# Phase-1 attention/convolution schedule: order of softmax steps and value stores, first convolution tap moved to ScalarE, timing of VectorE's dense evacuation

A Trainium2 kernel in raw Bass, reviewed for correctness before it was run.

## The reference

~~~python
import jax, jax.numpy as jnp
from jax import lax
import numpy as np
D_MODEL = 1024
BATCH = 1
SEQ = 1024
DEPTH = 1
DEC_BATCH = 8
DEC_SEQ = 8
PAST_LEN = 1024
PAGE_SIZE = 128
D_CONV = D_MODEL // 2
CONV_WIDTH = 3
N_HEADS = 8
HEAD_DIM = 64
D_ATT = N_HEADS * HEAD_DIM
D_FF = 4 * D_MODEL
Q_BLOCK = 128
RMS_EPS = 1e-6
SB_BIAS_INIT = -8.0
SPLIT_POINTS = (D_CONV, 2 * D_CONV, 3 * D_CONV,
                3 * D_CONV + D_ATT, 3 * D_CONV + 2 * D_ATT, 3 * D_CONV + 3 * D_ATT,
                3 * D_CONV + 3 * D_ATT + D_MODEL)
D_IN = 3 * D_CONV + 3 * D_ATT + 2 * D_MODEL
kernel_name = "hybrid_shortconv_stickbreaking_step"
def rmsnorm(x, w):
    xf = x.astype(jnp.float32)
    y = xf * lax.rsqrt(jnp.mean(xf * xf, axis=-1, keepdims=True) + RMS_EPS)
    return (y * w.astype(jnp.float32)).astype(x.dtype)
def stick_breaking_block(q, k, v, bias, q_pos, k_pos):
    z = (jnp.einsum('bhqd,bhkd->bhqk', q, k).astype(jnp.float32) * (HEAD_DIM ** -0.5)
         + bias.astype(jnp.float32)[None, :, None, None])
    causal = k_pos[None, :] < q_pos[:, None]
    log_beta = jax.nn.log_sigmoid(z)
    log_stay = jnp.where(causal, log_beta - z, 0.0)
    log_after = lax.cumsum(log_stay, axis=3, reverse=True) - log_stay
    w = jnp.where(causal, jnp.exp(log_beta + log_after), 0.0)
    return jnp.einsum('bhqk,bhkd->bhqd', w.astype(v.dtype), v)
def sb_prompt(q, k, v, bias):
    B, S = q.shape[0], q.shape[1]
    nb = S // Q_BLOCK
    qb = q.reshape(B, nb, Q_BLOCK, N_HEADS, HEAD_DIM).transpose(1, 0, 3, 2, 4)
    kt = k.transpose(0, 2, 1, 3)
    vt = v.transpose(0, 2, 1, 3)
    k_pos = jnp.arange(S)
    def one_block(args):
        q_blk, i = args
        q_pos = i * Q_BLOCK + jnp.arange(Q_BLOCK)
        return stick_breaking_block(q_blk, kt, vt, bias, q_pos, k_pos)
    o = lax.map(one_block, (qb, jnp.arange(nb)))
    return o.transpose(1, 0, 3, 2, 4).reshape(B, S, D_ATT)
def sb_sample(q, k_new, v_new, k_past, v_past, bias):
    B, L = q.shape[0], q.shape[1]
    P = k_past.shape[1]
    kt = jnp.concatenate([k_past, k_new], axis=1).transpose(0, 2, 1, 3)
    vt = jnp.concatenate([v_past, v_new], axis=1).transpose(0, 2, 1, 3)
    q_pos = P + jnp.arange(L)
    k_pos = jnp.arange(P + L)
    o = stick_breaking_block(q.transpose(0, 2, 1, 3), kt, vt, bias, q_pos, k_pos)
    return o.transpose(0, 2, 1, 3).reshape(B, L, D_ATT)
def hybrid_layer(x, conv_prev, k_past, v_past, norm1_w, w_in, conv_w, w_proj_conv,
                 w_proj_attn, att_bias, w_out, norm2_w, w_up, w_down):
    B, L = x.shape[0], x.shape[1]
    h = rmsnorm(x, norm1_w)
    proj = h @ w_in
    b_g, c_g, u, q, k, v, gate_conv, gate_att = jnp.split(proj, SPLIT_POINTS, axis=-1)
    cu = c_g * u
    cu_full = jnp.concatenate([conv_prev, cu], axis=1)
    conv = sum(conv_w[j] * cu_full[:, j:j + L] for j in range(CONV_WIDTH))
    y_conv = (b_g * conv) @ w_proj_conv
    new_conv = cu_full[:, L:]
    q = q.reshape(B, L, N_HEADS, HEAD_DIM)
    k = k.reshape(B, L, N_HEADS, HEAD_DIM)
    v = v.reshape(B, L, N_HEADS, HEAD_DIM)
    if k_past is None:
        o = sb_prompt(q, k, v, att_bias)
    else:
        o = sb_sample(q, k, v, k_past, v_past, att_bias)
    y_att = o @ w_proj_attn
    merged = jax.nn.sigmoid(gate_conv) * y_conv + jax.nn.sigmoid(gate_att) * y_att
    x = x + merged @ w_out
    f = rmsnorm(x, norm2_w) @ w_up
    x = x + jnp.square(jax.nn.relu(f)) @ w_down
    return x, new_conv, k, v
def setup_inputs(seed: int = 0) -> dict:
    key = jax.random.key(seed)
    ks = jax.random.split(key, 20)
    n_pages = PAST_LEN // PAGE_SIZE
    n_used = DEC_BATCH * n_pages
    n_pool = n_used + n_used // 4
    f32 = jnp.float32
    x_prompt = jax.random.normal(ks[0], (BATCH, SEQ, D_MODEL), f32)
    x_sample = jax.random.normal(ks[1], (DEC_BATCH, DEC_SEQ, D_MODEL), f32)
    cache_k = jax.random.normal(ks[2], (DEPTH, n_pool, PAGE_SIZE, N_HEADS, HEAD_DIM), f32)
    cache_v = jax.random.normal(ks[3], (DEPTH, n_pool, PAGE_SIZE, N_HEADS, HEAD_DIM), f32)
    state_conv = jax.random.normal(ks[4], (DEPTH, DEC_BATCH, CONV_WIDTH - 1, D_CONV), f32)
    page_table = jax.random.permutation(ks[5], n_pool)[:n_used].astype(jnp.int32).reshape(DEC_BATCH, n_pages)
    norm1_w = 1.0 + 0.02 * jax.random.normal(ks[6], (DEPTH, D_MODEL), f32)
    w_in = jax.random.normal(ks[7], (DEPTH, D_MODEL, D_IN), f32) * D_MODEL ** -0.5
    conv_w = jax.random.normal(ks[8], (DEPTH, CONV_WIDTH, D_CONV), f32) * CONV_WIDTH ** -0.5
    w_proj_conv = jax.random.normal(ks[9], (DEPTH, D_CONV, D_MODEL), f32) * D_CONV ** -0.5
    w_proj_attn = jax.random.normal(ks[10], (DEPTH, D_ATT, D_MODEL), f32) * D_ATT ** -0.5
    att_bias = SB_BIAS_INIT + 0.1 * jax.random.normal(ks[16], (DEPTH, N_HEADS), f32)
    w_out = jax.random.normal(ks[11], (DEPTH, D_MODEL, D_MODEL), f32) * D_MODEL ** -0.5
    norm2_w = 1.0 + 0.02 * jax.random.normal(ks[12], (DEPTH, D_MODEL), f32)
    w_up = jax.random.normal(ks[13], (DEPTH, D_MODEL, D_FF), f32) * D_MODEL ** -0.5
    w_down = jax.random.normal(ks[14], (DEPTH, D_FF, D_MODEL), f32) * D_FF ** -0.5
    norm_f_w = 1.0 + 0.02 * jax.random.normal(ks[15], (D_MODEL,), f32)
    return {"x_prompt": x_prompt, "x_sample": x_sample, "cache_k": cache_k, "cache_v": cache_v,
            "state_conv": state_conv, "page_table": page_table, "norm1_w": norm1_w, "w_in": w_in,
            "conv_w": conv_w, "w_proj_conv": w_proj_conv, "w_proj_attn": w_proj_attn,
            "att_bias": att_bias, "w_out": w_out,
            "norm2_w": norm2_w, "w_up": w_up, "w_down": w_down, "norm_f_w": norm_f_w}
def reference(x_prompt, x_sample, cache_k, cache_v, state_conv, page_table, norm1_w, w_in,
              conv_w, w_proj_conv, w_proj_attn, att_bias, w_out, norm2_w, w_up, w_down, norm_f_w):
    Bp, S = x_prompt.shape[0], x_prompt.shape[1]
    Bd = x_sample.shape[0]
    n_pages = page_table.shape[1]
    xp, xs = x_prompt, x_sample
    kp_l, vp_l, cp_l, ks_l, vs_l, cs_l = [], [], [], [], [], []
    for l in range(DEPTH):
        w = (norm1_w[l], w_in[l], conv_w[l], w_proj_conv[l], w_proj_attn[l], att_bias[l],
             w_out[l], norm2_w[l], w_up[l], w_down[l])
        conv0 = jnp.zeros((Bp, CONV_WIDTH - 1, D_CONV), xp.dtype)
        xp, cp, kp, vp = hybrid_layer(xp, conv0, None, None, *w)
        kp_l.append(kp.reshape(Bp, S // PAGE_SIZE, PAGE_SIZE, N_HEADS, HEAD_DIM))
        vp_l.append(vp.reshape(Bp, S // PAGE_SIZE, PAGE_SIZE, N_HEADS, HEAD_DIM))
        cp_l.append(cp)
        k_past = cache_k[l][page_table].reshape(Bd, n_pages * PAGE_SIZE, N_HEADS, HEAD_DIM)
        v_past = cache_v[l][page_table].reshape(Bd, n_pages * PAGE_SIZE, N_HEADS, HEAD_DIM)
        xs, cs, kn, vn = hybrid_layer(xs, state_conv[l], k_past, v_past, *w)
        ks_l.append(kn)
        vs_l.append(vn)
        cs_l.append(cs)
    y_prompt = rmsnorm(xp, norm_f_w)
    y_sample = rmsnorm(xs, norm_f_w)
    return (y_prompt, y_sample, jnp.stack(kp_l), jnp.stack(vp_l), jnp.stack(cp_l),
            jnp.stack(ks_l), jnp.stack(vs_l), jnp.stack(cs_l))
_drawn_inputs = setup_inputs
def setup_inputs(seed=0):
    import zlib
    import numpy as np
    out = dict(_drawn_inputs(seed))
    spreads = {}
    factors = {'cache_k': 5.94,
     'cache_v': 4.694,
     'w_proj_attn': 4.687,
     'att_bias': 8.0,
     'norm2_w': 3.39,
     'norm_f_w': 2.846}
    for name, (base, spread) in spreads.items():
        noise = np.random.default_rng([zlib.crc32(name.encode()), seed]).standard_normal(out[name].shape)
        drawn = base * np.exp(spread * noise) if base else spread * noise
        out[name] = __import__('jax').numpy.asarray(drawn.astype(out[name].dtype))
    for name, factor in factors.items():
        out[name] = (out[name] * factor).astype(out[name].dtype)
    return out
~~~

## The kernel before

This version passed the check below.

Parts that the change does not touch are left out, as marked.

~~~python
from contextlib import ExitStack
import collections
import concourse.bass as bass
from concourse import mybir
F32 = mybir.dt.float32
F32R = mybir.dt.float32r
I32 = mybir.dt.int32
ALU = mybir.AluOpType
ACT = mybir.ActivationFunctionType
P = 128
EPS = 1e-6
Z_MAX = 40.0
MASKED = -1e30
Q, K, V, C, U, B = range(6)
GRAN = 4
N_CONST = 2
N_COLS_IN = 6
N_EARLY, N_STEPS = 5, 78
CONV_STEPS = 7
def ds(start, size):
    return bass.ds(start, size)
def hybrid_layer(nc, x_prompt, x_sample, cache_k, cache_v, state_conv, page_table, norm1_w, w_in, conv_w,
                 w_proj_conv, w_proj_attn, att_bias, w_out, norm2_w, w_up, w_down, norm_f_w,
                 y_prompt, y_sample, k_prompt, v_prompt, conv_prompt, k_sample, v_sample, conv_sample):
    _, SEQ, D = x_prompt.shape
    NSEQ, NEW, _ = x_sample.shape
    _, N_POOL, PAGE, NH, HD = cache_k.shape
    N_PAGES = page_table.shape[1]
    DC = state_conv.shape[3]
    D_FF = w_up.shape[2]
    SMP = NSEQ * NEW
    NTOK = SEQ + SMP
    KT = D // P
    NB = SEQ // P
    NPAIR = NH * HD // P
    PAST = N_PAGES * PAGE
    KEYS = PAST + SMP
    NQ = D_FF // D
    NITER = NSEQ // 2
    assert PAGE == P and 2 * HD == P and DC == NPAIR * P and NB == 8 and PAST == 8 * P and 2 * NEW * NSEQ == P
    CH = [(0, 364), (364, 728), (728, NTOK)]
    COL = {Q: 3 * DC, K: 3 * DC + D // 2, V: 3 * DC + D, C: DC, U: 2 * DC, B: 0}
    COL_GC, COL_GA = 3 * DC + 3 * NH * HD, 3 * DC + 3 * NH * HD + D
# ... lines 44 to 58 left out
    with ctx:
        cursor = [(nc.sbuf_base + 31) // 32 * 32]
        def place(name, shape, dt, at=None):
            size = 4
            for n in shape[1:]:
# ... lines 64 to 75 left out
        N_OLD = 2 * NSEQ
        N_END = 2 + 2 * NSEQ
        AT_CW = NPAIR * N_OLD
        AT_W2 = AT_CW + 3 * NPAIR
        N_COL = AT_W2 + KT
# ... lines 81 to 89 left out
        WIDE = KT * NTOK
# ... lines 91 to 105 left out
        CW = 364
# ... lines 107 to 109 left out
        CWB = -(-4 * CW // 32) * 32
        XIN = r4 + 4 * NTOK + CWB
# ... lines 112 to 115 left out
        END = max(XIN + 4 * (NB + 1) * P, r4 + 4 * CWB + 4 * NTOK, r4 + 8 * NTOK)
        assert END <= nc.sbuf_usable_end
        gb = [place(f"gb{s}", [P, NTOK], F32, r3 + s * 4 * NTOK) for s in range(KT)]
        gates = nc.dram_tensor("gates", [2 * KT, P, NTOK], F32, kind="Internal").ap()
        NY = 3
# ... lines 121 to 128 left out
        NV = 2 + SEQ + NSEQ * (2 + NEW)
        NZ, NT = 4, 2
# ... lines 131 to 146 left out
        TILE = 4 * NEW
# ... lines 148 to 163 left out
        ps = ctx.enter_context(nc.psum_tensor("ps", [P, 8 * 512], F32))
        X_BANK = [2 + 2 * (b % 3) for b in range(NB + 1)]
        def bank(b, a=0, e=512):
            return ps[:, b * 512 + a:b * 512 + e]
        ZB, TURN, AVB = 3, 5, 7
        SUM = (2, 7)
        credits = []
        def sem(name, credit=0):
            s = ctx.enter_context(nc.semaphore(name))
# ... lines 173 to 230 left out
        f_turned, f_squared, f_root, f_rec, y_made = (sem(n) for n in ("f_turned", "f_squared", "f_root", "f_rec", "y_made"))
        y_out = [sem(f"y_out{s}") for s in range(NY)]
        UNITS = 2 * NB
        UNIT = [(h, t) for top in range(NB - 1, 0, -2) for h in range(2) for t in (top, top - 1)]
        def width(u):
            return (UNIT[u][1] + 1) * P
        def groups(u):
            n = width(u) // P
            return [(a, min(a + GRAN, n)) for a in range(0, n, GRAN)]
        def has(u):
            return 0 <= u < UNITS
        def is_pair_end(u):
            return has(u) and u % 2 == 1
        order = []
        def unit_slot(i, n, fill):
            if has(n + 1):
                order.append(("logits", i, n + 1))
            if has(n):
                order.append(("softplus", i, n))
            if has(n - 1):
                order.append(("suffix", i, n - 1))
            if has(n - 3):
                order.extend(("low", i, n - 3, j) for j in range(len(groups(n - 3))))
            if has(n + 1):
                order.append(("cap", i, n + 1))
            if has(n - 1):
                order.append(("weights", i, n - 1))
            if is_pair_end(n - 4):
                order.append(("out", i, n - 4))
            fill()
            if is_pair_end(n - 3):
                order.extend(("av", i, n - 3, j) for j in range(len(groups(n - 3))))
            if has(n - 2):
                order.extend(("turn", i, n - 2, j) for j in range(len(groups(n - 2))))
        FIRST, LAST = 2, UNITS + 3
        TAIL = UNITS - 1
        N_LATE = 8
        AHEAD = 0.95
        def work(n):
            return 4 * P + sum(width(u) for u in (n + 1, n - 1, n - 2, n - 3) if has(u))
        def nothing():
            pass
        def head_pair(i):
            dense = iter([(k, c) for k in range(6) for c in range(3)])
            late, taps = [], []
            upto = TAIL - 1
            total = sum(work(n) for n in range(FIRST, upto + 1))
            def dense_step():
                order.append(("dense", i, *next(dense)))
            def dense_halves(n):
                if taps:
                    order.append(taps.pop(0))
                seen = sum(work(m) for m in range(FIRST, n + 1))
                while n >= FIRST and len(late) < 2 * N_LATE and seen * 2 * N_LATE >= (len(late) + 1) * total * AHEAD:
                    half = len(late) % 2
                    chunk = next(dense) if half == 0 else late[-1][2:]
                    late.append((("first_half", "second_half")[half], i, *chunk))
                    if late[-1][0] == "first_half" and chunk == (B, 1):
                        order.extend(taps)
                        taps.clear()
                    order.append(late[-1])
                    if late[-1][0] == "first_half" and chunk == (B, 0):
                        taps.extend(("conv", i, w) for w in range(3))
            for n in range(5):
                dense_step()
                if i:
                    unit_slot(i - 1, TAIL + n, nothing)
            dense_step()
            dense_step()
            order.append(("k_out", i, 0))
            unit_slot(i, -1, nothing)
            dense_step()
            order.extend([("k_out", i, 1), ("k_out", i, 2)])
            unit_slot(i, 0, nothing)
            dense_step()
            order.append(("v_out", i, 0))
            unit_slot(i, 1, nothing)
            dense_step()
            order.extend([("v_out", i, 1), ("v_out", i, 2)])
            for n in range(FIRST, upto + 1):
                unit_slot(i, n, lambda: dense_halves(n))
            assert next(dense, None) is None and not taps
        N_GATE = 2 * 3 * 2 * KT
        gate_half = iter([("gate", t, c, half) for t in range(2 * KT) for c in range(3) for half in range(2)])
        def gate_chunk():
            order.append(next(gate_half))
            order.append(next(gate_half))
        for i in range(NPAIR):
            head_pair(i)
        for n in range(TAIL, LAST + 1):
            gate_chunk()
            unit_slot(NPAIR - 1, n, nothing)
        order.append(("p1_end",))
        order.extend(("load", "k", 0, g) for g in range(GRAN))
        BEGIN = 2 * (LAST + 1 - TAIL) + 3
        starts = [BEGIN, BEGIN + 10, BEGIN + 27, BEGIN + 44]
        chain = [starts[1], starts[2], starts[3], starts[3] + 17]
        beside = collections.defaultdict(list)
        for j in range(NITER):
            for t in range(4 * GRAN):
                h = starts[j] + (t // 2 if j == 0 else t)
                beside[h].append(("page", j, t))
                if t % GRAN == GRAN - 1:
# ... lines 334 to 337 left out
        for j in range(NITER):
# ... lines 339 to 341 left out
            at = chain[j]
            beside[at].extend([("s_new", j), ("s_cap", j)])
            beside[at + 1].append(("s_softplus", j))
            beside[at + 2].append(("s_suffix", j))
# ... lines 346 to 362 left out
        S_TURNS = [e for e in order if e[0] in ("page", "s_turn_w", "s_new", "s_out")]
        s_no = {e: n for n, e in enumerate(S_TURNS)}
        TURNS = [e for e in order if e[0] in ("k_out", "v_out", "turn")]
        turn_no = {e: n for n, e in enumerate(TURNS)}
        W_TURNS = [e for e in order if e[0] == "turn"]
        w_no = {e: n for n, e in enumerate(W_TURNS)}
        AVS = [e for e in order if e[0] == "av"]
# ... lines 370 to 373 left out
        N_DENSE = 18
        P1_DENSE = NPAIR * N_DENSE
        def chunk_read(eng, i, k, c):
            if k in (V, C):
                eng.wait_ge(dense_copied, i * 6 + 3 * (k - V) + c + 1)
            else:
                eng.wait_ge(dense_free, i * 12 + 3 * (k if k < V else k - 2) + c + 1 + 3)
        def bank_free(eng, i, k, c):
            if k == Q:
                eng.wait_ge(dense_free, i * 12 + c + 1)
            else:
                chunk_read(eng, i, k - 1, c)
        def by_dve(t):
            return t % 2 == 1
        def kct_copied(eng, j, t):
            if by_dve(t):
                eng.wait_ge(kct_dve, j * (2 * GRAN) + (t + 1) // 2)
            else:
                eng.wait_ge(kct_act, j * (2 * GRAN) + t // 2 + 1)
        def kct_free(eng, j, t):
            group = j * GRAN + t // GRAN
            if group >= 2:
                eng.wait_ge(logits_done, group - 1)
        def key_use(j):
            return 0 if j == 0 else 2 * j - 1
        def value_use(j):
            return 2 * NITER - 1 if j == NITER - 1 else 2 * j + 2
        def gate_no(e):
            return 3 * e[1] + e[2]
        def apart(eng):
            eng.sem_inc(passed, 1)
        def p1_over(eng):
            eng.wait_ge(o_made, NPAIR * NB)
            eng.wait_ge(dense_free, 12 * NPAIR + 3)
            eng.wait_ge(turned_used, len(AVS))
            for s in range(2):
                eng.wait_ge(stage_out[s], 48 * NPAIR + 1)
        block = ctx.enter_context(nc.Block())
        @block.sync
        def _(sp_):
            def weight_tile(slot, views, wait):
                sp_.wait_ge(w_split, wait)
                apart(sp_)
                dst = blocks(raw[slot])
                for half, view in enumerate(views):
                    sp_.dma_start(dst[:, half * 4:half * 4 + 4, :], view).then_inc(raw_in[slot], 16)
            def halves(w, k0, col):
                return [w[:, k0 + 4 * s:k0 + 4 * s + 4, ds(col, P)] for s in range(2)]
            sp_.dma_start(w1b[:, :], norm1_w.to_broadcast([P, D])).then_inc(w1_in, 16)
            for b in range(0, NB, 2):
                sp_.dma_start(blocks(xr, D)[:, b:b + 2, :], xp[:, b:b + 2, :]).then_inc(x_in[b // 2], 16)
            sp_.dma_start(xr[0:SMP, NB * D:(NB + 1) * D], xs).then_inc(x_in[NB // 2], 16)
            def store_rows(i, tile, j):
# ... lines 427 to 609 left out
        def _(pe):
            mm, tr = nc.tensor.matmul, nc.tensor.transpose
            def product(out, w, lo_w, ks, mov_h, mov_l, cols, first=True, last=True):
                n = len(ks)
                for a, k in enumerate(ks):
# ... lines 615 to 635 left out
            def turn_bank(e):
                n = turn_no[e]
                if n >= 2:
# ... lines 639 to 641 left out
                    else:
                        pe.wait_ge(stage_made, was[1] * 6 + 3 * (was[0] == "v_out") + was[2] + 1)
                return TURN + n % 2
            def s_turn_bank(e):
# ... lines 646 to 834 left out
            base = 6 * NPAIR + 3 * KT + 2
            def plain_tile(slot, tile_no, first_step, mov_h, mov_l, ready=None):
                pe.wait_ge(w_split, tile_no)
                for c in range(3):
# ... lines 839 to 894 left out
        def _(act):
            A = nc.scalar.activation
# ... lines 897 to 904 left out
            def root(b):
# ... lines 906 to 912 left out
                act.wait_ge(x_squared, b + 1)
                A(r[0:n, 1:2], r[0:n, 0:1], ACT.Sqrt, scale=1.0 / D, bias=eps[0:n, 0:1]).then_inc(x_root, 1)
            root(0)
            root(1)
            act.wait_ge(cols_turned, 1)
            A(ends[:, 0:AT_CW], bank(0, 0, AT_CW), ACT.Copy).then_inc(cols_made, 1)
            A(cols[:, :], bank(0, AT_CW, N_COL), ACT.Copy).then_inc(cols_made, 1)
            for b in range(NB + 1):
                if b + 2 <= NB:
                    root(b + 2)
                n, at = (P if b < NB else SMP), X_BANK[b] * 512
                act.wait_ge(x_turned, b + 1)
                A(blocks(xh, NTOK)[:, :, b * P:b * P + n], blocks(ps[:, at:at + D])[:, :, 0:n], ACT.Copy).then_inc(xh_done, 1)
            act.wait_ge(xl_done, NB + 1)
            act.wait_ge(consts_in, 16 * N_CONST)
            def evac(i, d):
# ... lines 929 to 931 left out
                if k in (Q, K):
                    act.wait_ge(dense_done, i * N_DENSE + d + 1)
                    A((qh, kh)[k][:, a:z], bank(d % 3, 0, z - a), ACT.Copy, scale=HD ** -0.5 if k == Q else 1.0).then_inc(evac_hi, 1)
                elif k == V:
                    if d % 3 == 0:
                        act.wait_ge(dense_free, i * 12 + 3)
                    act.wait_ge(dense_done, i * N_DENSE + d + 1)
                    A(vcu[:, a:z], bank(d % 3, 0, z - a), ACT.Copy).then_inc(dense_copied, 1)
                elif k == C:
                    act.wait_ge(dense_done, i * N_DENSE + d + 1)
                    apart(act)
                    A(br[:, ds(i * NTOK + a, z - a)], bank(d % 3, 0, z - a), ACT.Copy).then_inc(dense_copied, 1)
            def gate_evac(d):
                t, (a, z) = d // 3, CH[d % 3]
                if d % 3 == 0 and t >= 2:
                    act.wait_ge(gate_out[t % 2], 16 * (t // 2))
                act.wait_ge(gate_done, d + 1)
                A(gst[t % 2][:, a:z], bank(d % 2, 0, z - a), ACT.Copy).then_inc(gate_free, 1)
            act.preload_act_table_set("natural_log_exp_and_others")
            for e in order:
                if e[0] in ("dense", "first_half"):
                    d = e[1] * N_DENSE + 3 * e[2] + e[3]
                    if d > 0:
                        evac((d - 1) // N_DENSE, (d - 1) % N_DENSE)
                elif e[0] == "gate":
                    d = gate_no(e)
                    if e[3] == 0:
                        if d == 0:
                            evac(NPAIR - 1, N_DENSE - 1)
                        else:
                            gate_evac(d - 1)
                elif e[0] in ("k_out", "v_out"):
                    i = e[1]
                    m = 3 * (e[0] == "v_out") + e[2]
                    s = m % 2
                    act.wait_ge(turn_full, turn_no[e] + 1)
                    act.wait_ge(stage_out[s], i * 48 + 16 * (m // 2) + 1)
                    if m >= 5:
                        act.wait_ge(v_made, i * 3 + m - 4)
                    n, w = (P, 512) if e[2] < 2 else (SMP, P)
                    tb = (TURN + turn_no[e] % 2) * 512
                    A(stage[s][0:n, 0:w], ps[0:n, tb:tb + w], ACT.Copy).then_inc(stage_made, 1)
                elif e[0] == "softplus":
                    _, i, u = e
                    act.wait_ge(zc_ready, i * UNITS + u + 1)
                    A(sp[u % 2][:, 0:width(u)], zc[u % NZ][:, 0:width(u)], ACT.Exp).then_inc(exp_done, 1)
                    act.wait_ge(exp_done, i * UNITS + u + 1)
                    A(sp[u % 2][:, 0:width(u)], sp[u % 2][:, 0:width(u)], ACT.Ln, bias=1.0).then_inc(sp_made, 1)
                elif e[0] == "weights":
                    _, i, u = e
                    act.wait_ge(arg_made, i * UNITS + u + 1)
                    A(zc[u % NZ][:, 0:width(u)], zc[u % NZ][:, 0:width(u)], ACT.Exp).then_inc(w_made, 1)
                elif e[0] == "turn":
                    _, i, u, j = e
                    a, z = groups(u)[j]
                    n = both_turned((i, u), j)
                    x = UNIT[u][1] % 2 * P
                    act.wait_ge(turn_full, turn_no[e] + 1)
                    if u % 2 == 0 and n >= NT:
                        act.wait_ge(turned_used, n - NT + 1)
                    A(blocks(th[n % NT], 2 * P)[:, 0:z - a, x:x + P], blocks(bank(TURN + turn_no[e] % 2, 0, (z - a) * P)),
                      ACT.Copy).then_inc(th_made, 1)
                elif e[0] == "out":
                    _, i, u = e
# ... lines 996 to 999 left out
                    r, o = slice(h * HD, h * HD + HD), slice(HD - h * HD, 2 * HD - h * HD)
                    A(otmp[r, :], ps[o, AVB * 512:AVB * 512 + 2 * P], ACT.Copy).then_inc(otmp_made, 1)
                elif e[0] == "p1_end":
                    p1_over(act)
                    act.wait_ge(ends_turned, 1)
                    A(end_rows[:, :], ps[0:NPAIR * N_END, 2 * 512:2 * 512 + P], ACT.Copy).then_inc(end_rows_made, 1)
                    act.wait_ge(end_rows_made, 1)
                    for i in range(NPAIR):
# ... lines 1008 to 1010 left out
                elif e[0] == "page":
                    _, j, t = e
                    if not by_dve(t):
                        kct_free(act, j, t)
                        act.wait_ge(s_turned, s_no[e] + 1)
                        A(blocks(kct[t // GRAN % 2][:, :], 512)[:, :, t % GRAN * P:(t % GRAN + 1) * P],
                          blocks(bank(TURN + s_no[e] % 2)), ACT.Copy).then_inc(kct_act, 1)
                elif e[0] == "s_softplus":
                    j = e[1]
# ... lines 1020 to 1027 left out
                elif e[0] == "s_turn_w":
# ... lines 1029 to 1031 left out
                    act.wait_ge(s_turned, s_no[e] + 1)
                    A(swT[0:n, t * 512:t * 512 + w], ps[0:n, tb:tb + w], ACT.Copy).then_inc(swt_made, 1)
                elif e[0] == "s_new_sum":
                    _, j, n = e
                    act.wait_ge(so_full, j * 2 + n + 1)
                    A(so[n][:, :], ps[:, SUM[n] * 512:SUM[n] * 512 + P], ACT.Copy).then_inc(so_copied, 1)
            gate_evac(6 * KT - 1)
            act.wait_ge(so_made, 2 * NITER)
            act.wait_ge(ends_out, 16 * 2 * NPAIR)
            for k in range(KT):
                A(bh[:, k * NTOK:(k + 1) * NTOK], br[:, k * NTOK:(k + 1) * NTOK], ACT.Copy).then_inc(b_hi, 1)
            def sigmoids(f):
                for k in range(2):
# ... lines 1045 to 1048 left out
            for f in range(KT):
                for c in range(3):
# ... lines 1051 to 1053 left out
                    act.wait_ge(m_made, 3 * f + c + 1)
                    A(mh[:, f * NTOK + a:f * NTOK + z], gb[2 * f % KT][:, a:z], ACT.Copy).then_inc(m_hi, 1)
            with act.Fori(0, KT // 2) as j:
                for h in range(2):
                    f = j * 2 + h
                    for g in range(3):
# ... lines 1060 to 1062 left out
                        apart(act)
                        A(x1[:, ds(f * NTOK + g * 512, w)], bank(6 + n % 2, 0, w), ACT.Copy).then_inc(xt_free, 1)
                    for c in range(3):
                        n, (a, z) = 3 * h + c, CH[c]
                        act.wait_ge(step_free, j * 6 + n + 1 + 6)
                        apart(act)
                        A(yh[:, ds(f * NTOK + a, z - a)], x1[:, ds(f * NTOK + a, z - a)], ACT.Copy, scale=w2c[:, ds(f, 1)]).then_inc(y_hi, 1)
                        act.wait_ge(ssq_made, j * 6 + n + 1)
                        apart(act)
                        A(sqt[:, 0:z - a], x1[:, ds(f * NTOK + a, z - a)], ACT.Square).then_inc(sq_made, 1)
            for c in range(3):
                a, z = CH[c]
                act.wait_ge(rms_sum, c + 1)
                if c == 0:
                    act.wait_ge(xt_turned, 3 * KT)
                A(rms[:, a:z], bank(6 + c % 2, 0, z - a), ACT.Sqrt, scale=1.0 / D, bias=eps[:, 0:1]).then_inc(rms_root, 1)
            with act.Fori(0, NQ) as g:
                with act.Fori(0, KT // 2) as j:
                    for n in range(6):
# ... lines 1082 to 1086 left out
                        apart(act)
                        A(hh[:, ds((j * 2 + n // 3) * NTOK + a, z - a)], ts_[s][:, 0:z - a], ACT.Copy).then_inc(h_hi, 1)
            act.preload_act_table_set("sqrt_and_others")
            for b in range(NB + 1):
# ... lines 1091 to 1095 left out
                act.wait_ge(f_squared, b + 1)
                A(r[0:n, 1:2], r[0:n, 0:1], ACT.Sqrt, scale=1.0 / D, bias=eps[0:n, 0:1]).then_inc(f_root, 1)
        @block.vector
        def _(v):
            V_ = nc.vector
            v.wait_ge(const_step, N_EARLY)
            V_.tensor_copy(identr[:, :], ident[:, :]).then_inc(identr_made, 1)
            def scale_rows(b):
                n, r = (P if b < NB else SMP), stat[b]
                v.wait_ge(x_root, b + 1)
                V_.reciprocal(r[0:n, 2:3], r[0:n, 1:2]).then_inc(x_rec, 1)
                v.wait_ge(x_rec, b + 1)
                V_.scalar_tensor_tensor(out=xr[0:n, b * D:(b + 1) * D], in0=xr[0:n, b * D:(b + 1) * D], scalar=r[0:n, 2:3],
                                        in1=w1b[0:n, :], op0=ALU.mult, op1=ALU.mult).then_inc(x_scaled, 1)
            v.wait_ge(w1_in, 16)
            scale_rows(0)
            for b in range(NB + 1):
                if b < NB:
                    scale_rows(b + 1)
                n, at = (P if b < NB else SMP), X_BANK[b] * 512
                v.wait_ge(xh_done, b + 1)
                V_.tensor_tensor(blocks(xl, NTOK)[:, :, b * P:b * P + n], blocks(ps[:, at:at + D])[:, :, 0:n],
                                 f32(blocks(xh, NTOK)[:, :, b * P:b * P + n]), ALU.subtract).then_inc(xl_done, 1)
            v.wait_ge(consts_in, 16 * N_CONST)
            v.wait_ge(cols_made, 2)
            SB = 2 + SEQ
            def evac(i, d):
                k, c = d // 3, d % 3
                a, z = CH[c]
                src = bank(c, 0, z - a)
                if k in (V, C):
                    return
                v.wait_ge(dense_done, i * N_DENSE + d + 1)
                at = i * NTOK
                if k == Q:
                    e = min(z, SEQ)
                    v.wait_ge(evac_hi, i * 6 + d + 1)
                    if c == 2:
                        V_.tensor_scalar(qs[:, ds(i * SMP, SMP)], bank(c, e - a, z - a), HD ** -0.5, None, ALU.mult).then_inc(qs_made, 1)
                    V_.scalar_tensor_tensor(out=ql[:, a:e], in0=bank(c, 0, e - a), scalar=HD ** -0.5, in1=f32(qh[:, a:e]),
                                            op0=ALU.mult, op1=ALU.subtract).then_inc(dense_free, 1)
                elif k == K:
                    v.wait_ge(evac_hi, i * 6 + d + 1)
                    if c == 2:
                        V_.tensor_copy(ks[:, ds(i * SMP, SMP)], bank(c, SEQ - a, z - a)).then_inc(ks_made, 1)
                    V_.tensor_tensor(kl[:, a:z], src, f32(kh[:, a:z]), ALU.subtract).then_inc(dense_free, 1)
                elif k == U:
                    if c == 0:
                        v.wait_ge(turn_full, turn_no[("v_out", i, 2)] + 1)
                        V_.memset(vcu[:, 0:2], 0.0).then_inc(pad_made, 1)
                        V_.tensor_copy(vcu[:, SB:NV].rearrange("p (b x) -> p b x", x=2 + NEW)[:, :, 0:2],
                                       ends[:, ds(i * N_OLD, N_OLD)].rearrange("p (b w) -> p b w", w=2)).then_inc(pad_made, 1)
                    e = min(z, SEQ)
                    chunk_read(v, i, C, c)
                    ins = V_.tensor_tensor(vcu[:, 2 + a:2 + e], ps[:, c * 512:c * 512 + e - a], br[:, ds(at + a, e - a)], ALU.mult)
                    if c == 2:
                        ins.then_inc(conv_step, 1)
                        x = c * 512 + e - a
                        ins = V_.tensor_tensor(vcu[:, SB:NV].rearrange("p (b x) -> p b x", x=2 + NEW)[:, :, 2:2 + NEW],
                                               ps[:, x:x + SMP].rearrange("p (b t) -> p b t", t=NEW),
                                               br[:, ds(at + SEQ, SMP)].rearrange("p (b t) -> p b t", t=NEW), ALU.mult)
                    ins.then_inc(dense_free, 1)
                elif k == B:
                    if c == 0:
                        v.wait_ge(conv_step, i * CONV_STEPS + CONV_STEPS)
                    V_.tensor_tensor(br[:, ds(at + a, z - a)], src, br[:, ds(at + a, z - a)], ALU.mult).then_inc(dense_free, 1)
            def conv(i, w):
                if w == 0:
                    chunk_read(v, i, U, 2)
                    v.wait_ge(pad_made, i * 2 + 2)
                    v.wait_ge(conv_step, i * CONV_STEPS + 1)
                    V_.tensor_copy(ends[:, ds(i * 2 + AT_CW, 2)], vcu[:, SEQ:SEQ + 2]).then_inc(ends_made, 1)
                    V_.tensor_copy(ends[:, ds(i * N_OLD, N_OLD)].rearrange("p (b w) -> p b w", w=2),
                                   vcu[:, SB:NV].rearrange("p (b x) -> p b x", x=2 + NEW)[:, :, NEW:NEW + 2]).then_inc(ends_made, 1)
                wc = cols[:, ds(i + w * NPAIR, 1)]
                outs = (br[:, ds(i * NTOK, SEQ)], br[:, ds(i * NTOK + SEQ, SMP)].rearrange("p (b t) -> p b t", t=NEW))
                ins_ = (vcu[:, w:w + SEQ], vcu[:, SB:NV].rearrange("p (b x) -> p b x", x=2 + NEW)[:, :, w:w + NEW])
                for q in range(2):
                    if w == 0:
                        op = V_.tensor_scalar(outs[q], ins_[q], wc, None, ALU.mult)
                    else:
                        v.wait_ge(conv_step, i * CONV_STEPS + 1 + 2 * (w - 1) + q + 1)
                        op = V_.scalar_tensor_tensor(out=outs[q], in0=ins_[q], scalar=wc, in1=outs[q], op0=ALU.mult, op1=ALU.add)
                    op.then_inc(conv_step, 1)
            def own_q(j):
                for n in range(2):
                    for h in range(2):
                        r = slice(h * HD, h * HD + HD)
                        own = n * 2 * NEW + h * NEW
                        dst = qblk[r, n * NPAIR * TILE:(n + 1) * NPAIR * TILE].rearrange("p (w x) -> p w x", x=TILE)[:, :, own:own + NEW]
                        src = qs[r, :].rearrange("p (w x) -> p w x", x=SMP)[:, :, ds(j * (2 * NEW) + n * NEW, NEW)]
                        V_.tensor_copy(dst, src).then_inc(qblk_made, 1)
            for e in order:
                i = e[1] if len(e) > 1 else 0
                if e[0] in ("dense", "first_half"):
                    d = i * N_DENSE + 3 * e[2] + e[3]
                    if d > 0:
                        evac((d - 1) // N_DENSE, (d - 1) % N_DENSE)
                elif e[0] == "gate":
                    if gate_no(e) == 0 and e[3] == 0:
                        evac(NPAIR - 1, N_DENSE - 1)
                elif e[0] == "conv":
                    conv(i, e[2])
                elif e[0] == "cap":
                    u = e[2]
                    W, h = width(u), UNIT[u][0]
                    v.wait_ge(z_full, i * UNITS + u + 1)
                    bias = bias_p[:, ds(i * 2 + h, 1)]
                    if W > P:
                        V_.tensor_scalar(zc[u % NZ][:, 0:W - P], ps[:, ZB * 512:ZB * 512 + W - P], bias, Z_MAX, ALU.add, ALU.min)
                    V_.scalar_tensor_tensor(out=zc[u % NZ][:, W - P:W], in0=ps[:, ZB * 512 + W - P:ZB * 512 + W], scalar=bias,
                                            in1=diag_cap[:, :], op0=ALU.add, op1=ALU.min).then_inc(zc_ready, 1)
                elif e[0] == "suffix":
                    u = e[2]
                    W = width(u)
                    rev = sp[u % 2][:, 0:W][:, ::-1]
                    v.wait_ge(sp_made, i * UNITS + u + 1)
                    V_.tensor_tensor_scan(rev, rev, rev, 0.0, ALU.add, ALU.bypass).then_inc(suffix_made, 1)
                    v.wait_ge(suffix_made, i * UNITS + u + 1)
                    V_.tensor_tensor(zc[u % NZ][:, 0:W], zc[u % NZ][:, 0:W], sp[u % 2][:, 0:W], ALU.subtract).then_inc(arg_made, 1)
# ... lines 1216 to 1238 left out
                elif e[0] == "out":
# ... lines 1240 to 1243 left out
                    V_.tensor_tensor(br[r, ds(i * NTOK + (4 * NTOK + t // 2 * (2 * P)), 2 * P)], ps[r, AVB * 512:AVB * 512 + 2 * P],
                                     otmp[r, :], ALU.add).then_inc(o_made, 1)
                elif e[0] == "p1_end":
                    p1_over(v)
# ... lines 1248 to 1260 left out
                elif e[0] == "s_cap":
# ... lines 1262 to 1264 left out
                    V_.scalar_tensor_tensor(out=zs_c[:, PAST:KEYS], in0=bank(TURN + s_no[new] % 2, 0, SMP), scalar=bias_s[:, 0:1],
                                            in1=new_cap[:, ds(j * SMP, SMP)], op0=ALU.add, op1=ALU.min).then_inc(new_z_read, 1)
                    V_.tensor_scalar(zs_c[:, 0:PAST], ps[:, ZB * 512:ZB * 512 + PAST], bias_s[:, 0:1], Z_MAX,
                                     ALU.add, ALU.min).then_inc(s_zc, 1)
                    if j + 1 < NITER:
                        own_q(j + 1)
                elif e[0] == "s_suffix":
                    j = e[1]
                    rev = sp_s[:, :][:, ::-1]
                    v.wait_ge(s_sp, j + 1)
                    V_.tensor_tensor_scan(rev, rev, rev, 0.0, ALU.add, ALU.bypass).then_inc(s_suffix, 1)
                    v.wait_ge(s_suffix, j + 1)
                    V_.tensor_tensor(zs_c[:, :], zs_c[:, :], sp_s[:, :], ALU.subtract).then_inc(s_arg, 1)
# ... lines 1278 to 1287 left out
            for k in range(KT):
                x = slice(k * NTOK, (k + 1) * NTOK)
                v.wait_ge(b_hi, k + 1)
                V_.tensor_tensor(bl[:, x], br[:, x], f32(bh[:, x]), ALU.subtract).then_inc(b_lo, 1)
            def m_low(d):
                f, (a, z) = d // 3, CH[d % 3]
# ... lines 1294 to 1296 left out
            for d in range(3 * KT):
# ... lines 1298 to 1300 left out
                v.wait_ge(proj_done, d + 1)
                V_.tensor_tensor(gc, bank(2 + 2 * (d % 2), 0, z - a), gc, ALU.mult).then_inc(gated_c, 1)
                V_.tensor_tensor(ga, bank(3 + 2 * (d % 2), 0, z - a), ga, ALU.mult).then_inc(gated_a, 1)
                if d:
                    m_low(d - 1)
                v.wait_ge(gated_c, d + 1)
                v.wait_ge(gated_a, d + 1)
                V_.tensor_tensor(gc, gc, ga, ALU.add).then_inc(m_made, 1)
            m_low(3 * KT - 1)
            V_.memset(ssq[:, :], 0.0).then_inc(ssq_made, 1)
            with v.Fori(0, KT // 2) as j:
                for h in range(2):
                    f = j * 2 + h
                    for c in range(3):
# ... lines 1315 to 1318 left out
                        v.wait_ge(step_done, j * 6 + n + 1)
                        V_.tensor_tensor(x, bank(n, 0, z - a), x, ALU.add).then_inc(step_free, 1)
                        v.wait_ge(step_free, j * 6 + n + 1 + 6)
                        v.wait_ge(y_hi, j * 6 + n + 1)
                        V_.scalar_tensor_tensor(out=yl[:, y], in0=x, scalar=w2c[:, ds(f, 1)], in1=f32(yh[:, y]),
                                                op0=ALU.mult, op1=ALU.subtract).then_inc(y_lo, 1)
                        v.wait_ge(sq_made, j * 6 + n + 1)
                        v.wait_ge(ssq_made, j * 6 + n + 1)
                        V_.tensor_tensor(ssq[:, a:z], ssq[:, a:z], sqt[:, 0:z - a], ALU.add).then_inc(ssq_made, 1)
            for c in range(3):
                a, z = CH[c]
# ... lines 1330 to 1332 left out
            with v.Fori(0, NQ) as g:
                with v.Fori(0, KT // 2) as j:
# ... lines 1335 to 1339 left out
                    for n in range(6):
                        a, z = CH[n % 3]
                        v.wait_ge(step_done, g * (6 * KT) + j * 6 + 3 * KT + n + 1)
                        V_.scalar_tensor_tensor(out=tt[n % 2][:, 0:z - a], in0=bank(n, 0, z - a), scalar=0.0, in1=rms[:, a:z],
                                                op0=ALU.max, op1=ALU.mult).then_inc(step_free, 1)
                        if n >= 1:
                            low(n - 1)
                    low(5)
                with v.Fori(0, KT // 2) as j:
                    for n in range(6):
                        a, z = CH[n % 3]
                        x = x1[:, ds((j * 2 + n // 3) * NTOK + a, z - a)]
                        v.wait_ge(step_done, g * (6 * KT) + j * 6 + 6 * KT + n + 1)
                        V_.tensor_tensor(x, bank(n, 0, z - a), x, ALU.add).then_inc(step_free, 1)
            v.wait_ge(wf_in, 16)
            for b in range(NB + 1):
# ... lines 1356 to 1361 left out
                V_.scalar_tensor_tensor(out=yst[s][0:n, :], in0=ps[0:n, (b % 4) * 1024:(b % 4) * 1024 + D], scalar=r[0:n, 2:3],
                                        in1=wfb[0:n, :], op0=ALU.mult, op1=ALU.mult).then_inc(y_made, 1)
INPUTS = ["x_prompt", "x_sample", "cache_k", "cache_v", "state_conv", "page_table", "norm1_w", "w_in", "conv_w",
          "w_proj_conv", "w_proj_attn", "att_bias", "w_out", "norm2_w", "w_up", "w_down", "norm_f_w"]
def kernel(**inputs):
# ... lines 1367 to 1377 left out
    for name in INPUTS:
        a = np.ascontiguousarray(inputs[name])
        arrays["in_" + name] = a
        args.append(nc.dram_tensor("in_" + name, a.shape, mybir.dt.from_np(a.dtype), kind="ExternalInput").ap())
    for name, shape in shapes:
        args.append(nc.dram_tensor("out_" + name, shape, F32, kind="ExternalOutput").ap())
# ... lines 1384 to 1387 left out
~~~

## The change

The change rebalances the first phase between VectorE and ScalarE. The first convolution tap becomes a ScalarE copy with a per-partition scale. VectorE caps the next logits before it computes low parts, and evacuates a late dense chunk beside the second half of the following chunk instead of the first. The value stores move behind attention slots, so that the attention pipeline of a head pair starts sooner.

~~~diff
--- before.py
+++ after.py
@@ -248,12 +248,12 @@
             if has(n):
                 order.append(("softplus", i, n))
             if has(n - 1):
                 order.append(("suffix", i, n - 1))
+            if has(n + 1):
+                order.append(("cap", i, n + 1))
             if has(n - 3):
                 order.extend(("low", i, n - 3, j) for j in range(len(groups(n - 3))))
-            if has(n + 1):
-                order.append(("cap", i, n + 1))
             if has(n - 1):
                 order.append(("weights", i, n - 1))
             if is_pair_end(n - 4):
                 order.append(("out", i, n - 4))
@@ -302,14 +302,16 @@
             dense_step()
             order.extend([("k_out", i, 1), ("k_out", i, 2)])
             unit_slot(i, 0, nothing)
             dense_step()
+            unit_slot(i, 1, nothing)
             order.append(("v_out", i, 0))
-            unit_slot(i, 1, nothing)
             dense_step()
-            order.extend([("v_out", i, 1), ("v_out", i, 2)])
+            order.append(("v_out", i, 1))
             for n in range(FIRST, upto + 1):
                 unit_slot(i, n, lambda: dense_halves(n))
+                if n == FIRST:
+                    order.append(("v_out", i, 2))
             assert next(dense, None) is None and not taps
         N_GATE = 2 * 3 * 2 * KT
         gate_half = iter([("gate", t, c, half) for t in range(2 * KT) for c in range(3) for half in range(2)])
         def gate_chunk():
@@ -401,8 +403,13 @@
         def gate_no(e):
             return 3 * e[1] + e[2]
         def apart(eng):
             eng.sem_inc(passed, 1)
+        SB = 2 + SEQ
+        def taps(i, w):
+            return (cols[:, ds(i + w * NPAIR, 1)],
+                    (br[:, ds(i * NTOK, SEQ)], br[:, ds(i * NTOK + SEQ, SMP)].rearrange("p (b t) -> p b t", t=NEW)),
+                    (vcu[:, w:w + SEQ], vcu[:, SB:NV].rearrange("p (b x) -> p b x", x=2 + NEW)[:, :, w:w + NEW]))
         def p1_over(eng):
             eng.wait_ge(o_made, NPAIR * NB)
             eng.wait_ge(dense_free, 12 * NPAIR + 3)
             eng.wait_ge(turned_used, len(AVS))
@@ -970,8 +977,15 @@
                         act.wait_ge(v_made, i * 3 + m - 4)
                     n, w = (P, 512) if e[2] < 2 else (SMP, P)
                     tb = (TURN + turn_no[e] % 2) * 512
                     A(stage[s][0:n, 0:w], ps[0:n, tb:tb + w], ACT.Copy).then_inc(stage_made, 1)
+                elif e[0] == "conv" and e[2] == 0:
+                    i = e[1]
+                    wc, outs, ins_ = taps(i, 0)
+                    chunk_read(act, i, U, 2)
+                    act.wait_ge(pad_made, i * 2 + 2)
+                    for q in range(2):
+                        A(outs[q], ins_[q], ACT.Copy, scale=wc).then_inc(conv_step, 1)
                 elif e[0] == "softplus":
                     _, i, u = e
                     act.wait_ge(zc_ready, i * UNITS + u + 1)
                     A(sp[u % 2][:, 0:width(u)], zc[u % NZ][:, 0:width(u)], ACT.Exp).then_inc(exp_done, 1)
@@ -1117,9 +1131,8 @@
                 V_.tensor_tensor(blocks(xl, NTOK)[:, :, b * P:b * P + n], blocks(ps[:, at:at + D])[:, :, 0:n],
                                  f32(blocks(xh, NTOK)[:, :, b * P:b * P + n]), ALU.subtract).then_inc(xl_done, 1)
             v.wait_ge(consts_in, 16 * N_CONST)
             v.wait_ge(cols_made, 2)
-            SB = 2 + SEQ
             def evac(i, d):
                 k, c = d // 3, d % 3
                 a, z = CH[c]
                 src = bank(c, 0, z - a)
@@ -1166,18 +1179,14 @@
                     v.wait_ge(conv_step, i * CONV_STEPS + 1)
                     V_.tensor_copy(ends[:, ds(i * 2 + AT_CW, 2)], vcu[:, SEQ:SEQ + 2]).then_inc(ends_made, 1)
                     V_.tensor_copy(ends[:, ds(i * N_OLD, N_OLD)].rearrange("p (b w) -> p b w", w=2),
                                    vcu[:, SB:NV].rearrange("p (b x) -> p b x", x=2 + NEW)[:, :, NEW:NEW + 2]).then_inc(ends_made, 1)
-                wc = cols[:, ds(i + w * NPAIR, 1)]
-                outs = (br[:, ds(i * NTOK, SEQ)], br[:, ds(i * NTOK + SEQ, SMP)].rearrange("p (b t) -> p b t", t=NEW))
-                ins_ = (vcu[:, w:w + SEQ], vcu[:, SB:NV].rearrange("p (b x) -> p b x", x=2 + NEW)[:, :, w:w + NEW])
-                for q in range(2):
-                    if w == 0:
-                        op = V_.tensor_scalar(outs[q], ins_[q], wc, None, ALU.mult)
-                    else:
+                else:
+                    wc, outs, ins_ = taps(i, w)
+                    for q in range(2):
                         v.wait_ge(conv_step, i * CONV_STEPS + 1 + 2 * (w - 1) + q + 1)
-                        op = V_.scalar_tensor_tensor(out=outs[q], in0=ins_[q], scalar=wc, in1=outs[q], op0=ALU.mult, op1=ALU.add)
-                    op.then_inc(conv_step, 1)
+                        V_.scalar_tensor_tensor(out=outs[q], in0=ins_[q], scalar=wc, in1=outs[q], op0=ALU.mult,
+                                                op1=ALU.add).then_inc(conv_step, 1)
             def own_q(j):
                 for n in range(2):
                     for h in range(2):
                         r = slice(h * HD, h * HD + HD)
@@ -1186,9 +1195,9 @@
                         src = qs[r, :].rearrange("p (w x) -> p w x", x=SMP)[:, :, ds(j * (2 * NEW) + n * NEW, NEW)]
                         V_.tensor_copy(dst, src).then_inc(qblk_made, 1)
             for e in order:
                 i = e[1] if len(e) > 1 else 0
-                if e[0] in ("dense", "first_half"):
+                if e[0] in ("dense", "second_half"):
                     d = i * N_DENSE + 3 * e[2] + e[3]
                     if d > 0:
                         evac((d - 1) // N_DENSE, (d - 1) % N_DENSE)
                 elif e[0] == "gate":
~~~

## The check

The check is the build for the chip, then a run in the instruction-level simulator with its race detector on. The run must end, and the outputs must be finite and agree with the reference within bounds. The ways it can end:

A. it passes
B. a data race: two accesses to the same memory (SBUF, PSUM or DRAM) that nothing orders, a PSUM bank conflict among them
C. a semaphore race: a wait that different increments can meet, or an increment or clear that is not ordered with a wait and can change what the wait sees
D. deadlock or hang: instructions wait on each other for ever, whether the build finds the cycle, the simulator stops, or the run times out
E. NaN or inf turns up in an output or on the way
F. wrong values: finite, but they differ from the reference by more than the check allows
G. a read of memory that was never written or still holds another tile's data, or an access out of bounds
H. the build refuses the kernel: no space, an operand or instruction that the hardware rules do not allow, or a check of the builder such as low-precision accumulation
I. the chip stops the program with an error

## The review, before the run

Engines walk `order` in program order. Every moved entry therefore has to keep its producer ahead of its consumer, both on one engine and across engines.

**Late dense chunks against the convolution taps (VectorE).** Ten dense steps run before slot `FIRST`. The eight late chunks are C1, C2, U0, U1, U2, B0, B1, B2, which give halves 0 to 15.

In units of P, `work(n)` for n = 2..14 is 26, 33, 31, 31, 27, 25, 23, 23, 19, 17, 15, 15, 11, total 296. A half is issued for each 296·0.95/16 = 17.575 units seen.
- After slot 7: 173/17.575 = 9.8, so 9 halves have been issued, up to U2's first.
- After slot 8: 196/17.575 = 11.15, so 11. Slot 8 issues U2 `second_half` and B0 `first_half`, and the latter fills the list of taps.
- Slot 9's `fill()` begins with `order.append(taps.pop(0))`, which is `("conv", i, 0)`. Only then does B0 `second_half` follow.

VectorE now evacuates at `if e[0] in ("dense", "second_half")`, so chunk U2 is evacuated at B0's second half, after `conv` 0. `conv(i, 0)` on VectorE still opens with `chunk_read(v, i, U, 2)`. That is `dense_free >= 12i + 3*2 + 2 + 1 + 3 = 12i + 12`.

The available increments are 3 initial, 12 per earlier pair, and Q, K, U0, U1 = 8 of this pair, giving 12i + 11. The missing one comes from VectorE's own U2 evacuation, later in the same stream. VectorE waits for itself. ScalarE's new tap waits for the same count and stops too. Before the change, U2 was evacuated at B0 `first_half` in slot 8, ahead of the tap.

**Turn banks: `v_out` 2, `cap`, `low`.** There are two turn banks. `v_out` 2 now follows slot 2, whose turns are (0,0) and (0,1), so `turn_bank` makes it wait for the user two places back, turn (0,0). That bank should be free only when `low` of unit 0 has read it; the exact wait is in omitted lines.

On VectorE, `low` of unit 0 stands in slot 3, now behind `cap` 4. `cap` waits on `z_full` for logits 4, which PE issues in slot 3, after `v_out` 2. That closes PE → VectorE → PE already in pair 0, earlier than the tap. Either reorder alone would be harmless here: ordinary slots have logits before turns, and the old `v_out` 2 preceded slot 2.

**`conv_step`, now raised by two engines.** The count is still 7 per pair: 1 + 2 (ScalarE) + 4. Tap 1's wait for `7i+3` could in principle be met by VectorE's own tap-1 increment instead of ScalarE's second. Tap 1 falls in slot 10, behind a `low` that should need a ScalarE `turn` copy issued after tap 0, so the order probably holds. It would matter only if the run got that far.

**ScalarE reading `vcu`.** ScalarE does not wait for `conv_step`, but `dense_free` from the later sample multiply covers the prompt multiply. `cap` relies on the same in-order completion, since its first instruction has no increment. The pad is covered by `pad_made`.

**Tap 0 against the saved ends.** VectorE copies from `vcu` while ScalarE reads it, and both only read. U0 of the next pair rewrites `vcu` after VectorE's own later taps, which wait for `conv_step`.

**Names and shapes.** The list `taps` in `head_pair` is local and shadows the new helper harmlessly. `SB` is the same value hoisted. The views are unchanged, and the scale is a `[P, 1]` fp32 column.

**Numerics.** A copy with a scale replaces a multiply by the same scalar, so no loss is expected. ScalarE's function table is unaffected, as copy is in every set (the Trainium skill, "ScalarE: Activation LUTs").

**Stage buffers.** `v_out` keeps its own order 0, 1, 2, and `m` does not change, so the `stage_out` and `v_made` counts hold.

Least trust: the move of VectorE's evacuation to `second_half` while the taps are still released by B0's `first_half`. The visible lines alone make this a self-wait.

Chances: A 2%, B 2%, C 3%, D 90%, E 0.5%, F 1%, G 0.5%, H 1%, I 0%.

Forecast: D

## The result

The version deadlocked.

~~~text
DeadlockException: Deadlock detected!
simulate(): machine quiescent with 17 timeline(s) still parked — deadlock:
  core 0 I-11274: parked on SemWait { wait: SyncWait { sync_type: semaphore, id: 137, ant_name: Some("stage_made"), wait_mode: sem_ge_imm, wait_value: Some(6), wait_reg: None }, receive_overhead_ns: 7 }
  core 0 I-11276: parked on DeviceAcquire { device: Engine { engine: DVE, component: WAIT_STAGE }, role: OTHER, parts: DeviceParts { mask: 65535, mode: 0 } }
  core 0 I-11278: parked on DeviceAcquire { device: Engine { engine: DVE, component: WAIT_STAGE }, role: OTHER, parts: DeviceParts { mask: 65535, mode: 0 } }
  core 0 I-11280: parked on DeviceAcquire { device: Engine { engine: DVE, component: WAIT_STAGE }, role: OTHER, parts: DeviceParts { mask: 65535, mode: 0 } }
  core 0 I-11281: parked on DeviceAcquire { device: Engine { engine: DVE, component: WAIT_STAGE }, role: OTHER, parts: DeviceParts { mask: 65535, mode: 0 } }
  core 0 I-11283: parked on DeviceAcquire { device: Engine { engine: DVE, component: WAIT_STAGE }, role: OTHER, parts: DeviceParts { mask: 65535, mode: 0 } }
  core 0 I-11285: parked on DeviceAcquire { device: Engine { engine: DVE, component: WAIT_STAGE }, role: OTHER, parts: DeviceParts { mask: 65535, mode: 0 } }
  core 0 I-11287: parked on DeviceAcquire { device: Engine { engine: DVE, component: WAIT_STAGE }, role: OTHER, parts: DeviceParts { mask: 65535, mode: 0 } }
  core 0 I-11289: parked on DeviceAcquire { device: Engine { engine: DVE, component: WAIT_STAGE }, role: OTHER, parts: DeviceParts { mask: 65535, mode: 0 } }
  core 0 I-11296: parked on DeviceAcquire { device: Engine { engine: DVE, component: ISSUE_QUEUE }, role: OTHER, parts: DeviceParts { mask: 65535, mode: 0 } }
  core 0 I-191: parked on SemWait { wait: SyncWait { sync_type: semaphore, id: 137, ant_name: Some("stage_made"), wait_mode: sem_ge_imm, wait_value: Some(6), wait_reg: None }, receive_overhead_ns: 0 }
  core 0 I-1925: parked on SemWait { wait: SyncWait { sync_type: semaphore, id: 122, ant_name: Some("dense_done"), wait_mode: sem_ge_reg, wait_value: None, wait_reg: Some("Pool_tmp_1909") }, receive_overhead_ns: 8 }
  core 0 I-2598: parked on SemWait { wait: SyncWait { sync_type: semaphore, id: 129, ant_name: Some("tl_made"), wait_mode: sem_ge_imm, wait_value: Some(1), wait_reg: None }, receive_overhead_ns: 12 }
  core 0 I-9581: parked on SemWait { wait: SyncWait { sync_type: semaphore, id: 126, ant_name: Some("turn_full"), wait_mode: sem_ge_imm, wait_value: Some(8), wait_reg: No
~~~

## The repair

A later version passed the same check. Against the failing version:

~~~diff
--- before.py
+++ after.py
@@ -279,44 +279,46 @@
                 order.append(("dense", i, *next(dense)))
             def dense_halves(n):
                 if taps:
                     order.append(taps.pop(0))
                 seen = sum(work(m) for m in range(FIRST, n + 1))
                 while n >= FIRST and len(late) < 2 * N_LATE and seen * 2 * N_LATE >= (len(late) + 1) * total * AHEAD:
                     half = len(late) % 2
                     chunk = next(dense) if half == 0 else late[-1][2:]
                     late.append((("first_half", "second_half")[half], i, *chunk))
-                    if late[-1][0] == "first_half" and chunk == (B, 1):
+                    if late[-1][0] == "second_half" and chunk == (B, 1):
                         order.extend(taps)
                         taps.clear()
                     order.append(late[-1])
-                    if late[-1][0] == "first_half" and chunk == (B, 0):
+                    if late[-1][0] == "second_half" and chunk == (B, 0):
                         taps.extend(("conv", i, w) for w in range(3))
+            def late_work(n):
+                dense_halves(n)
+                if n == FIRST:
+                    order.append(("v_out", i, 2))
             for n in range(5):
                 dense_step()
                 if i:
                     unit_slot(i - 1, TAIL + n, nothing)
             dense_step()
             dense_step()
             order.append(("k_out", i, 0))
             unit_slot(i, -1, nothing)
             dense_step()
             order.extend([("k_out", i, 1), ("k_out", i, 2)])
             unit_slot(i, 0, nothing)
             dense_step()
             unit_slot(i, 1, nothing)
             order.append(("v_out", i, 0))
             dense_step()
             order.append(("v_out", i, 1))
             for n in range(FIRST, upto + 1):
-                unit_slot(i, n, lambda: dense_halves(n))
-                if n == FIRST:
-                    order.append(("v_out", i, 2))
+                unit_slot(i, n, lambda: late_work(n))
             assert next(dense, None) is None and not taps
         N_GATE = 2 * 3 * 2 * KT
         gate_half = iter([("gate", t, c, half) for t in range(2 * KT) for c in range(3) for half in range(2)])
         def gate_chunk():
             order.append(next(gate_half))
             order.append(next(gate_half))
         for i in range(NPAIR):
             head_pair(i)
         for n in range(TAIL, LAST + 1):
~~~

## Which parts matter

Each of these was run through the same check:

- only the part of the repair at lines 288 to 288 (from `if late[-1][0] == "first_half" and chunk == (B, 1):`) of the failing version: deadlocked, as before
- only the part of the repair at lines 292 to 294 (from `if late[-1][0] == "first_half" and chunk == (B, 0):`) of the failing version: deadlocked, as before
- the repair without its part at lines 288 to 288 (from `if late[-1][0] == "first_half" and chunk == (B, 1):`) of the failing version: failed with a semaphore race ("SemaphoreRace: DVE (I-11390) waits for semaphore $150 conv_step >= 3, which can be met by Activation (I-9682) (incremented it to 3) and also by DVE (I-11388) (incremented it to 4): on hardware the wait may pass after either.")
- the repair without its part at lines 311 to 313 (from `unit_slot(i, n, lambda: dense_halves(n))`) of the failing version: deadlocked, as before

## Why

**The fault.** In `head_pair` the change puts `order.append(("v_out", i, 2))` after the whole of slot `FIRST` (2), so behind that slot's `turn` entries. The old place was before the slot.

**Counting `TURNS` in pair 0.** `k_out` 0, 1, 2 are numbers 0 to 2, and `v_out` 0 and 1 are 3 and 4. Unit 0 is 8·P wide, so `groups(0)` has two parts, and its turns (0,0) and (0,1) are 5 and 6. `v_out` 2 becomes 7.

**Order in the code.** On PE, turn (0,0) comes first, then turn (0,1), then `v_out` 2. On VectorE, `v_out` 2 comes first. `low` of unit 0 follows in slot 3, because `low` is emitted for `n - 3`.

**The cycle, matched to the message:**
- PE, at `v_out` 2, needs the bank of turn 5. The parked wait `tl_made` >= 1 fits `turn_bank` waiting for the first `low`.
- ScalarE, at `v_out` 2, waits for `turn_no[e] + 1` = 8. That is the parked `turn_full` >= 8.
- The VectorE queue is parked behind `stage_made` >= 6. In the printed lines only ScalarE's stage copies raise `stage_made`. Five precede `v_out` 2, so the sixth is `v_out` 2 itself.
- The first `low`, which PE needs, stands behind that VectorE wait.

So PE waits for VectorE, VectorE for ScalarE, and ScalarE for PE. VectorE's handler for `v_out` and the `tl_made` increment are in omitted lines; their roles are inferred from these values.

**The repair.** `late_work` issues `v_out` 2 inside `fill()`, which `unit_slot` calls before `av` and `turn`. `v_out` 2 becomes turn 5. Its bank's former user is then `v_out` 0, whose wait is `stage_made` >= 4, met by a ScalarE copy that stands ahead of `v_out` 2. This removes the cycle by reordering. The run of the repair without lines 311 to 313 deadlocked, so this part is necessary.

**The other two parts.** Neither cures this deadlock: each alone deadlocked, and so did both together.

Lines 292 to 294 answer another fault, found by reading. VectorE now evacuates U2 at B0's `second_half`. `conv` 0, released at B0's `first_half` in slot 8 and issued in slot 9 ahead of B0's `second_half`, waits for that evacuation (`dense_free` >= 12i + 12, with 12i + 11 available). No run printed isolates this self-wait. No run of the repair without 292 to 294 is printed.

Line 288 is shown to matter by its own run. With taps released at B0's `second_half` (slot 9), `conv` 0 is issued in slot 10. Without line 288, B1's `first_half`, also in slot 10, flushes `conv` 1 and 2 right behind it. Tap 1's first half waits only for `conv_step` >= 2. Its increment to 4 can then satisfy the second half's wait for 3 in place of ScalarE's second increment, and that is the reported semaphore race. With line 288, tap 1 falls in slot 11. The threshold scheme itself is unchanged, so the placement is what orders it.

**Not at fault.** The earlier `cap`, tap 0 on ScalarE and the hoisted `SB` all stay in the version that passed.

**Not settled.** No printed run shows whether lines 311 to 313 alone would get past this deadlock and stop at the tap. "As before" does not print those runs' messages.

## On a chip

It should hang a chip too, since three in-order instruction streams wait on semaphores that only each other's later instructions would raise. The Trainium skill, "Debugging Trainium Hangs", lists an unsatisfiable set of semaphore waits as a cause of kernel hangs. This rests on that page and the code; no chip run is shown.

## The review in hindsight

The letter was right, and the review placed a PE–VectorE cycle at `v_out` 2, "already in pair 0, earlier than the tap". Two steps were wrong.

It closed that cycle through `cap` 4, which would also block but is not the first wait VectorE meets, and said "Either reorder alone would be harmless here", which holds for `cap` but, by the cycle above, not for `v_out` 2. The tool shows VectorE held on `stage_made` >= 6, the stage copy of `v_out` 2. By the entries' order that hold comes before slot 3's `cap`, and the repair keeps the `cap` move. VectorE's `v_out` handler is left out. The visible `act.wait_ge(v_made, i * 3 + m - 4)` does show that the staged values have another consumer, which could have prompted the question of who stalls on `v_out` 2.

It also gave the least trust to the tap. Its counts there stand, but the runs with the tap lines repaired and `v_out` 2 unmoved still deadlocked, so the tap was not the only stop, and the parked waits, which fit `v_out` 2 of pair 0, show that it was not the first.

The remark that tap 1's wait for `7i+3` could be met by VectorE's own increment was borne out when a partial repair brought the taps together.

## What to carry to other kernels

When entries move in a schedule that several in-order engines share, recount the turns of each rotating bank. For every moved entry, check that the release of its bank's previous user precedes it on every engine that handles it. When an evacuation moves to a later step, check every consumer that waits for it, and move any that now stands ahead of it on the evacuating engine. When a second engine starts to raise a counter, check that no wait can be met by the waiting engine's own increment in place of the other engine's; here taps 0 and 1 raced when issued in one slot, while the version with them in consecutive slots passed.
